# A change to a kernel

A Trainium2 kernel in raw Bass. Each change is traced through the code before it is run; then its result is given, and at the end why.

## The inputs

From the reference program:

~~~python
D_MODEL = 1024
BATCH = 1
SEQ = 512
DEPTH = 2
CHUNK = 64
Q_BLOCK = 128
EPS = 1e-6
SSD_HEAD_DIM = 64
SSD_WIDTH = D_MODEL // 2
SSD_HEADS = SSD_WIDTH // SSD_HEAD_DIM
SSD_GROUPS = 2
SSD_STATE = 64
CONV_WIDTH = 4
XBC_WIDTH = SSD_WIDTH + 2 * SSD_GROUPS * SSD_STATE
POOL_WINDOWS = (2, 4, 8, 16)
POOL_GROUPS = len(POOL_WINDOWS)
POOL_WIDTH = D_MODEL // 4
POOL_GROUP_DIM = POOL_WIDTH // POOL_GROUPS
SB_HEAD_DIM = 64
SB_WIDTH = D_MODEL // 4
SB_HEADS = SB_WIDTH // SB_HEAD_DIM
MIX_WIDTH = SSD_WIDTH + POOL_WIDTH + SB_WIDTH
IN_WIDTH = SSD_WIDTH + XBC_WIDTH + SSD_HEADS + POOL_WIDTH + 3 * SB_WIDTH
PEER_HEADS = 8
PEER_TOPK = 16
N_KEYS = 128
N_EXPERTS = N_KEYS * N_KEYS
PEER_QDIM = 256
PEER_HALF = PEER_QDIM // 2
PEER_BLOCK = 128
kernel_name = "hybrid_ssd_pool_stickbreak_peer"
_drawn_inputs = setup_inputs
def setup_inputs(seed: int = 0):
    key = jax.random.key(seed)
    ks = jax.random.split(key, 22)
    L, D = DEPTH, D_MODEL
    f32 = jnp.float32
    nrm = jax.random.normal
    dt0 = jnp.exp(jax.random.uniform(ks[9], (L, SSD_HEADS), f32,
                                     float(np.log(1e-3)), float(np.log(1e-1))))
    return {
        'x': nrm(ks[0], (BATCH, SEQ, D), f32),
        'c': nrm(ks[1], (BATCH, D), f32),
        'ada_w': nrm(ks[2], (L, D, 6 * D), f32) * (0.5 * D ** -0.5),
        'ada_b': nrm(ks[3], (L, 6 * D), f32) * 0.01,
        'mix_norm_g': 1.0 + 0.05 * nrm(ks[4], (L, D), f32),
        'ffn_norm_g': 1.0 + 0.05 * nrm(ks[5], (L, D), f32),
        'w_in': nrm(ks[6], (L, D, IN_WIDTH), f32) * D ** -0.5,
        'conv_w': nrm(ks[7], (L, CONV_WIDTH, XBC_WIDTH), f32) * CONV_WIDTH ** -0.5,
        'conv_b': nrm(ks[8], (L, XBC_WIDTH), f32) * 0.01,
        'dt_bias': dt0 + jnp.log(-jnp.expm1(-dt0)),
        'a_log': jnp.log(jax.random.uniform(ks[10], (L, SSD_HEADS), f32, 1.0, 16.0)),
        'd_skip': 1.0 + 0.05 * nrm(ks[11], (L, SSD_HEADS), f32),
        'ssd_norm_g': 1.0 + 0.05 * nrm(ks[12], (L, SSD_WIDTH), f32),
        'pool_w': nrm(ks[13], (L, POOL_GROUPS, POOL_GROUP_DIM, POOL_GROUP_DIM), f32) * POOL_GROUP_DIM ** -0.5,
        'pool_scale': 1.0 + 0.1 * nrm(ks[14], (L, POOL_WIDTH), f32),
        'w_out': nrm(ks[15], (L, MIX_WIDTH, D), f32) * MIX_WIDTH ** -0.5,
        'peer_wq': nrm(ks[16], (L, D, PEER_HEADS * PEER_QDIM), f32) * D ** -0.5,
        'peer_keys': nrm(ks[17], (L, PEER_HEADS, 2, N_KEYS, PEER_HALF), f32) * PEER_HALF ** -0.5,
        'peer_u': nrm(ks[18], (L, N_EXPERTS, D), f32) * D ** -0.5,
        'peer_v': nrm(ks[19], (L, N_EXPERTS, D), f32),
        'final_norm_g': 1.0 + 0.05 * nrm(ks[20], (D,), f32),
    }
def setup_inputs(seed=0):
    import zlib
    import numpy as np
    out = dict(_drawn_inputs(seed))
    spreads = {}
    factors = {'conv_b': 3.489}
    for name, (base, spread) in spreads.items():
        noise = np.random.default_rng([zlib.crc32(name.encode()), seed]).standard_normal(out[name].shape)
        drawn = base * np.exp(spread * noise) if base else spread * noise
        out[name] = jnp.asarray(drawn.astype(out[name].dtype))
    for name, factor in factors.items():
        out[name] = (out[name] * factor).astype(out[name].dtype)
    return out
~~~

## The kernel

This version passes the check below. Parts that the changes do not touch are left out, as marked.

~~~python
from contextlib import ExitStack
import concourse.bass as bass
from concourse import mybir
F32 = mybir.dt.float32
F32R = mybir.dt.float32r
F16 = mybir.dt.float16
BF16 = mybir.dt.bfloat16
U32 = mybir.dt.uint32
ALU = mybir.AluOpType
ACT = mybir.ActivationFunctionType
AX = mybir.AxisListType
P = 128
LAYERS = 2
D = 1024
KT = D // P
T = 512
# ... lines 17 to 28 left out
N_KEYS = 128
# ... lines 30 to 32 left out
EV0 = U0 + N_KEYS
STREAM = EV0 + N_KEYS
TAKEN = EV0
assert EV0 % 2 == 0 and U0 % 2 == 0 and WQ0 % 2 == 0 and OUT0 % 2 == 0
PAD = 16
PJW = PAD + T
ADA_SETS = 3
ADA_COLS = 2 * D
ADA_GROUPS = ADA_COLS // T
ADA_SLOTS = 3
# ... lines 43 to 48 stand in the diff
HK = PH * TOPK
assert HK == P
PAIR_BOXES = ((0, 1, 16), (1, 4, 8), (4, 8, 4), (8, 16, 1))
PAIRS = sum((b - a) * w for a, b, w in PAIR_BOXES)
assert all(any(a <= i < b and j < w for a, b, w in PAIR_BOXES) for i in range(TOPK) for j in range(TOPK)
           if (i + 1) * (j + 1) <= TOPK)
EXTRA = 32
SLOTS = P // EXTRA
TG = P + EXTRA
TD = T - TG
RAWS = 3
GROUP = 4
GROUPS = N_KEYS // GROUP
# ... lines 62 to 66 left out
QUAD = 4
# ... lines 68 to 79 left out
DOUBLE = [*range(7, 72, 8), 75]
# ... lines 81 to 91 left out
def quads_of(n):
# ... lines 93 to 95 left out
    first = i + len([d for d in DOUBLE if d < i])
# ... lines 97 to 109 left out
UG = HK + EXTRA
GATHERS = 2 * UG
# ... lines 112 to 156 left out
class Steps:
    def __init__(self, eng, sem, settled=None):
        self.eng, self.sem, self.settled, self.n = eng, sem, settled, 0
    def settle(self):
        self.eng.sem_inc(self.settled, 1)
    def mark(self, ins):
        ins.then_inc(self.sem, 1)
        self.n += 1
        return self.n
    def link(self, ins):
        ins.then_inc(self.sem, 1)
        self.n += 1
        self.eng.wait_ge(self.sem, self.n)
def build(nc, xT, cT, final_g, adaw, wst, params, keysT, u_0, u_1, v_0, v_1, g_dram, a_dram, outT):
    u_rows, v_rows = (u_0, u_1), (v_0, v_1)
    ctx = ExitStack()
    with ctx:
        def sb(name, shape, dt=F32, where=ctx):
            return where.enter_context(nc.sbuf_tensor(name, shape, dt))
        def sem(name):
            return ctx.enter_context(nc.semaphore(name))
        ident = sb("ident", [P, P])
# ... lines 179 to 187 left out
        token_of = sb("token_of", [P, EXTRA])
# ... lines 189 to 192 left out
        mod = sb("mod", [P, 6, KT])
        mod_raw = sb("mod_raw", [P, 6 * KT])
        gs = sb("gs", [P, 2, KT])
        over_h = ExitStack()
        vacc = sb("vacc", [P, D], where=over_h)
        vacc2 = sb("vacc2", [P, D], where=over_h)
# ... lines 199 to 206 left out
        w_hi = [sb(f"w_hi{s}", [P, KT, P], F32R) for s in range(2)]
        w_lo = [sb(f"w_lo{s}", [P, KT, P], F32R) for s in range(2)]
        tiny = sb("tiny", [P, 16, 32])
# ... lines 210 to 212 left out
        dt_sum = tiny[:, 0, 24:32]
        def ada_place(n):
            late = n - ADA_CHUNKS
            if ADA_SLOTS <= late < GAP_ADA:
                rows = 4 * (late - ADA_SLOTS)
                return pj[:, rows:rows + 4, :].rearrange("p a t -> p (a t)")[:, 0:ADA_COLS]
            if n < 3 or n >= ADA_CHUNKS:
                return ada_buf[:, n % ADA_SLOTS, :]
            if n < 6:
                return first_ada[:, n - 3, :]
            if n < KT:
                rows = Z0 if n == 6 else Q0
                return pj[:, rows:rows + 4, :].rearrange("p a t -> p (a t)")[:, 0:ADA_COLS]
            if n % 2 == 0:
                return nrm[:, :, :].rearrange("p a t -> p (a t)")
            if n < 2 * KT:
                return pj[:, Q0:Q0 + 4, :].rearrange("p a t -> p (a t)")[:, 0:ADA_COLS]
            return h32[:, 0:4, :].rearrange("p a t -> p (a t)")
# ... lines 231 to 357 left out
        c_hi = [c_hi_first[:, 0, :], c_hi_first[:, 1, :], c_hi_late[:, 0, :], c_hi_late[:, 1, :]]
        c_lo = [c_lo_first[:, 0, :]] + [c_lo_late[:, s, :] for s in range(3)]
# ... lines 360 to 363 left out
        ada_row = [sb(f"ada_row{s}", [P, T], where=late) for s in range(2)]
        late.close()
        def row_place(n):
            return h32[:, 5 + n, :] if n in (1, 2) else ada_row[n % 2][:, :]
# ... lines 368 to 372 left out
        banks = ctx.enter_context(nc.psum_tensor("banks", [P, 8, T], F32))
        bank = [banks[:, i, :] for i in range(8)]
        s_const = sem("const_ready")
# ... lines 376 to 379 left out
        s_par = sem("params_in")
        s_keys = sem("keys_in")
        s_ada0 = [sem(f"first_ada_in{k}") for k in range(KT)]
        s_ada = [sem(f"ada_in{s}") for s in range(ADA_SLOTS)]
        s_gap = [sem(f"gap_ada_in{s}") for s in range(GAP_ADA - ADA_SLOTS)]
# ... lines 385 to 392 stand in the diff
        s_wh = sem("w_hi_ready")
        s_wl = sem("w_lo_ready")
        s_tile = sem("tile_done")
        s_high = sem("w_hi_used")
        s_taken = sem("tile_taken")
# ... lines 398 to 401 left out
        s_rows = sem("root_rows_done")
        s_x = sem("x_updated")
        s_nrm = sem("normed_ready")
# ... lines 405 to 488 left out
        s_gd = sem("gathered_used")
# ... lines 490 to 497 left out
        s_chi = sem("coef_hi_ready")
        s_coef = sem("coef_ready")
        s_out = sem("out_sum_done")
        s_fin = sem("result_ready")
        s_ret = sem("result_stored")
        def ada_sem(n):
            if n < KT:
                return s_ada0[n], 16
            in_gap = lambda m: ADA_SLOTS <= m - ADA_CHUNKS < GAP_ADA
            if in_gap(n):
                return s_gap[n - ADA_CHUNKS - ADA_SLOTS], 16
            s = n % ADA_SLOTS
            return s_ada[s], 16 * len([m for m in range(s, n + 1, ADA_SLOTS) if m >= KT and not in_gap(m)])
# ... lines 511 to 520 left out
        def _(sp):
            sp.dma_start(cond[:, :], cT).then_inc(s_cin, 16)
            for h in range(2):
                half = slice(h * KT // 2, (h + 1) * KT // 2)
                sp.dma_start(x[:, half, :], xT[:, half, :]).then_inc(s_in[h], 16)
            def load_w(l, n):
                g = l * STREAM + n
                if g >= RAWS:
                    sp.wait_ge(s_wh, g - RAWS + 1)
                    sp.wait_ge(s_wl, g - RAWS + 1)
# ... lines 531 to 534 left out
            def load_acts(l, g):
                s = g % 2
                if g >= 3:
                    sp.wait_ge(s_cp, l * N_KEYS + (g - 1) * GROUP)
# ... lines 539 to 541 left out
            def load_gates(l, g):
                s = g % 2
                rows = row_of(g * GROUP)
                if g >= 2:
                    sp.wait_ge(s_cp, l * N_KEYS + (g - 1) * GROUP)
# ... lines 547 to 550 left out
            for k in range(KT):
                sp.dma_start(ada_place(k), adaw[0, k]).then_inc(s_ada0[k], 16)
# ... lines 553 to 588 left out
        def _(pool):
            pool.memset(ones[:, :], 1.0).then_inc(s_const, 1)
            pool.memset(ident[:, :], 0.0).then_inc(s_const, 1)
            pool.memset(tri_le[:, :], 1.0).then_inc(s_const, 1)
            pool.memset(ge_first[:, :], -1.0).then_inc(s_const, 1)
            pool.memset(tri_lt[:, :], 1.0).then_inc(s_const, 1)
            pool.iota(iota[:, :], pattern=[[1, P]], base=0, channel_multiplier=0,
                      allow_small_or_imprecise_dtypes=True).then_inc(s_const, 1)
            pool.iota(inv_count[:, :, :], pattern=[[0, 2], [1, PAD]], base=1, channel_multiplier=0,
                      allow_small_or_imprecise_dtypes=True).then_inc(s_const, 1)
            pool.wait_ge(s_const, 7)
            pool.affine_select(out=ident[:, :], in_=ident[:, :], compare_op=ALU.not_equal, fill=1.0,
                               base=0, pattern=[[-1, P]], channel_multiplier=1).then_inc(s_const, 1)
            pool.affine_select(out=tri_le[:, :], in_=tri_le[:, :], compare_op=ALU.is_ge, fill=0.0,
                               base=0, pattern=[[1, P]], channel_multiplier=-1).then_inc(s_const, 1)
            pool.affine_select(out=neg_ge[:, :], in_=ge_first[:, :], compare_op=ALU.is_ge, fill=0.0,
                               base=0, pattern=[[-1, P]], channel_multiplier=1).then_inc(s_const, 1)
            pool.affine_select(out=tri_lt[:, :], in_=tri_lt[:, :], compare_op=ALU.is_gt, fill=0.0,
                               base=0, pattern=[[1, P]], channel_multiplier=-1).then_inc(s_const, 1)
# ... lines 608 to 614 stand in the diff
                    pool.wait_ge(s_adat, n - ADA_SLOTS + 1)
                if n == 2 * KT + 1:
                    pool.wait_ge(s_dtg, 1)
                pool.dma_start(ada_place(n), adaw[l, c]).then_inc(ada_sem(n)[0], 16)
            for c in range(KT, ADA_CHUNKS):
                load_ada(0, c)
            def lo(l, n):
                g = l * STREAM + n
                pool.wait_ge(s_tile, g - 1)
                pool.wait_ge(s_wh, g + 1)
                pool.tensor_tensor(w_lo[g % 2][:, :, :].rearrange("p a b -> p (a b)"), w_raw[:, g % RAWS, :],
                                   w_hi[g % 2][:, :, :].rearrange("p a b -> p (a b)").bitcast(F32),
                                   ALU.subtract).then_inc(s_wl, 1)
            def gather(l, k):
                if AHEAD_SLOTS <= k < AHEAD:
                    pool.wait_ge(s_gd, l * GATHERS + k - AHEAD_SLOTS + 1)
                if k >= AHEAD + RING:
                    pool.wait_ge(s_gd, l * GATHERS + k - RING + 1)
# ... lines 633 to 639 left out
            for l in range(LAYERS):
# ... lines 641 to 645 left out
                for n in range(POOL_LO0, POOL_LO1):
                    if n == POOL_LO0:
                        pool.wait_ge(s_wl, l * STREAM + n)
                    lo(l, n)
                    if n - U0 == POOL_GATHERS.index(max(POOL_GATHERS)):
                        if l == 0:
                            pool.wait_ge(s_adam, 2 * ADA_SETS)
# ... lines 653 to 659 left out
        def _(act):
            steps = Steps(act, s_act)
            def hi(l, n):
                g = l * STREAM + n
                if g == LAYERS * STREAM:
                    return
                act.wait_ge(s_raw[g % RAWS], (g // RAWS + 1) * 16)
                of, tile = divmod(g - 2, STREAM)
                if g >= 2 and tile >= U0:
                    act.wait_ge(s_high, of * 2 * N_KEYS + tile - U0 + 1)
                    act.wait_ge(s_wl, g - 1)
                elif g >= 2:
                    act.wait_ge(s_tile, g - 1)
                nc.scalar.activation(w_hi[g % 2][:, :, :].rearrange("p a b -> p (a b)"), w_raw[:, g % RAWS, :],
                                     ACT.Copy).then_inc(s_wh, 1)
            def norm_square(k):
                nc.scalar.activation(h32[:, k, :], x[:, k, :], ACT.Square).then_inc(s_sq, 1)
            def seed_root(psum, c, eps, sem_out):
                steps.link(nc.scalar.activation(nrm[:, 0, c], psum, ACT.Ln, bias=eps))
                nc.scalar.activation(nrm[:, 2, c], nrm[:, 0, c], ACT.Exp, scale=-0.5).then_inc(sem_out, 1)
            def norm_root(m):
                act.wait_ge(s_ssum, m + 1)
# ... lines 682 to 698 stand in the diff
            def ada_rows(at, i):
                n = at * ADA_SETS + i
                act.wait_ge(s_adat, n * KT + KT)
                if n >= 2:
                    act.wait_ge(s_adam, n - 1)
                nc.scalar.activation(row_place(n), bank[ADA_BANK[at][i]][:, :], ACT.Copy).then_inc(s_arow, 1)
            act.wait_ge(s_cin, 16)
            nc.scalar.activation(tiny[:, 0, 0:KT], cond[:, :], ACT.Silu).then_inc(s_cond, 1)
            for l in range(LAYERS):
# ... lines 708 to 711 left out
                    elif k % (KT // 2) == 0:
                        act.wait_ge(s_in[k // (KT // 2)], 16)
                    norm_square(k)
                if l == 0:
                    act.wait_ge(s_const, 16)
                norm_root(2 * l)
# ... lines 718 to 724 stand in the diff
                def conv_silu(j):
                    act.wait_ge(s_conv, l * CONVS + j + 1)
                    nc.scalar.activation(xbc[:, j, :], xbc[:, j, :], ACT.Silu).then_inc(s_xbc, 1)
                def seg_exp(tt):
                    for g in range(2):
                        act.wait_ge(s_seg, l * 8 + tt * 2 + g + 1)
# ... lines 731 to 742 left out
                def keep_high(h):
                    act.wait_ge(s_nlk, l * 4 + h + 1)
                    nc.scalar.activation(nlk_hi[h][:, :], nlk[h % 2][:, :], ACT.Copy).then_inc(s_nh, 1)
                def tile_copy(n):
                    scale = HD ** -0.5 if n in (Q0, Q0 + PAIR) else 1.0
                    nc.scalar.activation(pj[:, n, PAD:PJW], bank[n % 2][:, :], ACT.Copy, scale=scale).then_inc(s_taken, 1)
                for n in range(N_IN - 1):
                    if n == 7:
# ... lines 751 to 753 left out
                        nc.scalar.activation(tiny[:, 13, :], tiny[:, 12, :], ACT.Exp).then_inc(s_dec, 1)
# ... lines 755 to 760 left out
                    if n == 2:
                        act.wait_ge(s_dtg, l + 1)
                        nc.scalar.activation(dt_part, bank[4][:, :], ACT.Copy).then_inc(s_dtp, 1)
                    if n == 3:
                        act.wait_ge(s_dt1, l + 1)
                        nc.scalar.activation(tiny[:, 3, :], tiny[:, 2, :], ACT.Exp)
                        nc.scalar.activation(tiny[:, 4, 0:HEADS], pcol("a_log"), ACT.Exp).then_inc(s_dt2, 1)
                        act.wait_ge(s_dt3, l + 1)
                        nc.scalar.activation(tiny[:, 6, :], tiny[:, 5, :], ACT.Ln).then_inc(s_dt4, 1)
# ... lines 770 to 781 left out
                act.wait_ge(s_tile, l * STREAM + N_IN)
# ... lines 783 to 790 left out
                nc.scalar.activation(hH[:, 4:6, :], mixed[:, 4:6, :], ACT.Copy).then_inc(s_hh, 1)
                act.wait_ge(s_vt, l + 1)
                for j in range(2):
                    ins = nc.scalar.activation(v_tok[:, :, j * P:(j + 1) * P],
                                               bank[5 + j][:, :].rearrange("p (t c) -> p t c", t=NT), ACT.Copy)
                ins.then_inc(s_vtv, 1)
# ... lines 797 to 799 left out
                for g in range(2):
                    act.wait_ge(s_ymix, l * 2 + g + 1)
                    nc.scalar.activation(hH[:, 2 * g:2 * g + 2, :], mixed[:, 2 * g:2 * g + 2, :], ACT.Copy).then_inc(s_hh, 1)
# ... lines 803 to 814 left out
                nc.scalar.activation(hH[:, 6, :], mixed[:, 6, :], ACT.Copy).then_inc(s_hh, 1)
# ... lines 816 to 821 left out
                nc.scalar.activation(hH[:, 7, :], mixed[:, 7, :], ACT.Copy).then_inc(s_hh, 1)
# ... lines 823 to 835 left out
                for n in range(N_Q):
# ... lines 837 to 839 left out
                    nc.scalar.activation(qT[:, s, :], bank[s][:, :], ACT.Copy).then_inc(s_taken, 1)
# ... lines 841 to 846 left out
                for n in range(N_KEYS):
                    for q in quads_of(n):
                        act.wait_ge(s_eq, l * QUADS + q + 1)
                        for t in range(QUAD):
                            at = q * QUAD + t
                            oh = oneh[q % OH_SLOTS][:, 1, t, :]
                            ins = nc.scalar.activation(oh.bitcast(BF16), oh, ACT.Copy, scale=gate_pow[:, at:at + 1])
                        ins.then_inc(s_bp, 1)
# ... lines 855 to 858 left out
                    act.wait_ge(s_tile, l * STREAM + U0 + n + 1)
                    nc.scalar.activation(act_out[:, p % 2, n % 2, :], bank[n % 2][:, 0:TD], ACT.Gelu).then_inc(s_taken, 1)
                    if n == ROW_STOP[3] + 1:
                        act.wait_ge(s_htr2, l + 1)
                        for h in range(2):
                            nc.scalar.activation(htok2[:, h * T:(h + 1) * T], bank[3 + h][:, :], ACT.Copy).then_inc(s_htv, 1)
# ... lines 865 to 867 left out
                    for tt in range(2, NT + 1):
# ... lines 869 to 878 left out
                        nc.scalar.activation(gate_pow[:, c], bank[2][:, 2 * P + t0:3 * P], ACT.Copy).then_inc(s_idx, 1)
                    for q in quads_of(n):
# ... lines 881 to 885 left out
                        nc.scalar.activation(
                            home[:, :, i * QUAD:(i + 1) * QUAD], by_expert(q),
                            ACT.Copy, scale=2.0 ** -GATE_UP).then_inc(s_gv, 1)
# ... lines 889 to 893 left out
                    if n >= N_KEYS - 2:
                        b = n - (N_KEYS - 2)
                        act.wait_ge(s_cp, l * N_KEYS + b + 1)
                        nc.scalar.activation(c_hi[b], coef[:, b, :], ACT.Copy).then_inc(s_chi, 1)
                act.wait_ge(s_gd, l * GATHERS + UG)
                nc.scalar.activation(gcoef[:, :], gact[:, :], ACT.Gelu).then_inc(s_ga, 1)
                for b in range(N_KEYS):
                    if b + 2 < N_KEYS:
                        act.wait_ge(s_cp, l * N_KEYS + b + 3)
                        nc.scalar.activation(c_hi[(b + 2) % GROUP], coef[:, b % 2, :], ACT.Copy).then_inc(s_chi, 1)
# ... lines 904 to 911 left out
        def _(pe):
            mm = nc.tensor.matmul
            steps = Steps(pe, None, s_pset)
            def project(l, n, s, tokens=None):
                t = slice(0, T) if tokens is None else tokens
                pe.wait_ge(s_wh, l * STREAM + n + 1)
                pe.wait_ge(s_taken, l * TAKEN + n + 1)
                for a, b in ((w_hi, hH), (w_hi, hL), (w_lo, hH)):
                    if a is w_lo:
                        pe.wait_ge(s_wl, l * STREAM + n + 1)
# ... lines 922 to 925 left out
                    if b is hL and tokens is not None:
                        last.then_inc(s_high, 1)
                last.then_inc(s_tile, 1)
            def project_pair(l, n, rhs):
                pe.wait_ge(s_wh, l * STREAM + n + 2)
                pe.wait_ge(s_wl, l * STREAM + n + 2)
                pe.wait_ge(s_taken, l * TAKEN + n + 2)
                both = [(k, s) for k in range(PAIR_K) for s in range(2)]
                for k, s in both + [(k, s) for s in range(2) for k in range(PAIR_K, KT)]:
# ... lines 935 to 939 left out
                    if k == KT - 1:
                        last.then_inc(s_tile, 1)
            def norm_groups(m):
                for k in range(KT):
# ... lines 944 to 947 left out
                    for j in range(NT):
                        last = mm(bank[3][32 * j:32 * j + 32, 0:P], ones[:, 0:32], h32[:, k, j * P:(j + 1) * P],
                                  start=(k == 0), stop=(k == KT - 1))
                last.then_inc(s_ssum, 1)
            def root_rows(out, c):
                for j in range(NT):
                    last = mm(out[:, j * P:(j + 1) * P], ident[:, 32 * j:32 * j + 1].broadcast_to([P, P]),
                              nrm[:, 2, c:c + P], start=True, stop=True)
                return last
            def norm_rows(m):
                pe.wait_ge(s_nroot, m + 1)
                root_rows(bank[2], 0).then_inc(s_rows, 1)
            def unread(count):
                for _ in range(count):
                    mm(bank[5][:, 0:P], ident[:, :], ones[:, :], start=True, stop=True)
            pe.sem_inc(s_taken, 2)
# ... lines 964 to 975 stand in the diff
                        last = mm(bank[ADA_BANK[at][i]][32 * j:32 * j + 32, :],
                                  tiny[:, 0, k:k + 1].broadcast_to([P, 32]),
                                  ada_place(n)[:, j * T:(j + 1) * T], start=(k == 0), stop=(k == KT - 1))
                    last.then_inc(s_adat, 1)
                def modulation(at, i, b):
                    n = at * ADA_SETS + i
                    pe.wait_ge(s_arow, n + 1)
                    out = bank[b][:, i * 2 * KT:(i + 1) * 2 * KT].rearrange("p (j m) -> p m j", m=T // P)
                    for m in range(T // P):
# ... lines 985 to 1009 stand in the diff
                        pe.wait_ge(s_wl, 2)
                        pe.wait_ge(s_taken, 2)
                    pe.wait_ge(s_rhs, k + 1)
                    for s in range(2):
                        for a, b in ((w_hi, hH), (w_hi, hL), (w_lo, hH)):
                            last = mm(bank[s][:, :], a[s][:, k, :], b[:, k, :],
                                      start=(k == 0 and a is w_hi and b is hH),
                                      stop=(k == KT - 1 and a is w_lo))
                        if k == KT - 1:
                            last.then_inc(s_tile, 1)
                if l == 0:
                    pe.wait_ge(s_const, 11)
                    unread(10)
                    norm_groups(0)
# ... lines 1024 to 1036 stand in the diff
                    norm_groups(2 * l)
                    unread(8)
                    norm_rows(2 * l)
                    unread(10)
                    project_pair(l, 0, l * RHS_PARTS)
                dta = tiny[:, 7, :].rearrange("p (t h) -> p t h", t=NT)
                def dt_groups():
                    pe.wait_ge(s_h32, l + 1)
                    w_dt = PCOL["w_dt"][0]
                    for k in range(KT):
                        last = mm(bank[4][32 * (k % 4):32 * (k % 4) + 32, :],
# ... lines 1048 to 1050 left out
                def dt_tokens():
                    pe.wait_ge(s_dtp, l + 1)
                    if l == 0:
                        pe.wait_ge(s_const, 16)
                    for tt in range(NT):
                        last = mm(bank[4][:, tt * HEADS:(tt + 1) * HEADS], dt_part[:, tt * P:(tt + 1) * P], dt_sum,
                                  start=True, stop=True)
                    last.then_inc(s_dtm, 1)
                def decay_sums():
                    pe.wait_ge(s_dta, l + 1)
                    mm(bank[5][:, 64:96], tri_le[:, :], tiny[:, 7, :], start=True, stop=True)
                    mm(bank[5][:, 96:128], ones[:, :], tiny[:, 7, :], start=True, stop=True).then_inc(s_acs, 1)
# ... lines 1063 to 1225 left out
                def out_blocks(o, first, ks, t0):
                    for k in range(len(ks)):
                        b = o * len(ks) + k
                        t, c = OUT0 + t0 + b // KT, b % KT
                        if c == 0 or k == 0:
                            pe.wait_ge(s_wh, l * STREAM + t + 1)
                            pe.wait_ge(s_wl, l * STREAM + t + 1)
# ... lines 1233 to 1236 left out
                        if c == KT - 1:
                            last.then_inc(s_tile, 1)
# ... lines 1239 to 1267 left out
                if l == 0:
                    pe.wait_ge(s_arow, ADA_SETS)
# ... lines 1270 to 1374 left out
                def gate_quad(u):
                    oh = oneh[u % OH_SLOTS]
                    for t in range(QUAD):
                        for part in range(2):
                            last = mm(by_expert(u)[:, :, t], oh[:, 2 + part, t, :], oh[:, 1, t, :].bitcast(BF16),
# ... lines 1380 to 1394 left out
                    for u in quads_of(n):
                        pe.wait_ge(s_oh, l * QUADS + u + 1)
                        pe.wait_ge(s_bp, l * QUADS + u + 1)
                        pe.wait_ge(s_gv, l * QUADS + u + 1)
                        gate_quad(u)
# ... lines 1400 to 1406 stand in the diff
                        if first and k < 2:
                            pe.wait_ge(s_taken, l * TAKEN + TAKEN + 1 + k)
                        mm(bank[k][:, TG:T], w_hi[j % 2][:, k, :], c_hi[j], start=first, stop=False)
                    pe.wait_ge(s_coef, l * N_KEYS + b + 1)
                    for k in range(KT):
                        last = mm(bank[k][:, TG:T], w_hi[j % 2][:, k, :], c_lo[j], start=False, stop=False)
# ... lines 1413 to 1426 stand in the diff
                for j in range(GROUP):
                    v_block(j, j, first=(j == 0))
# ... lines 1429 to 1436 stand in the diff
        @block.vector
        def _(dve):
            steps = Steps(dve, s_dve, s_dset)
            link = steps.link
            v = nc.vector
            def lo(l, n):
                g = l * STREAM + n
                if g == LAYERS * STREAM:
                    return
                if g >= 2:
                    dve.wait_ge(s_tile, g - 1)
                dve.wait_ge(s_wh, g + 1)
                v.tensor_tensor(w_lo[g % 2][:, :, :].rearrange("p a b -> p (a b)"), w_raw[:, g % RAWS, :],
                                w_hi[g % 2][:, :, :].rearrange("p a b -> p (a b)").bitcast(F32),
                                ALU.subtract).then_inc(s_wl, 1)
# ... lines 1452 to 1455 left out
            def normed(m):
                dve.wait_ge(s_root, m + 1)
                inv_root(bank[3][:, 0:P], D, slice(0, P)).then_inc(s_nroot, 1)
            def modulated(l, which):
                def scaled(k):
                    v.scalar_tensor_tensor(h32[:, k, :], x[:, k, :], gs[:, which, k:k + 1], bank[2][:, :],
                                           ALU.mult, ALU.mult).then_inc(s_nrm, 1)
                dve.wait_ge(s_rows, 2 * l + which + 1)
                scaled(0)
                scaled(1)
                for k in range(KT):
                    dve.wait_ge(s_hh, l * HI_PARTS + (which * (KT + 5) + k + 1))
                    v.scalar_tensor_tensor(hL[:, k, :], h32[:, k, :], mod[:, 3 * which, k:k + 1],
                                           hH[:, k, :].bitcast(F32), ALU.add, ALU.subtract).then_inc(s_rhs, 1)
                    if k + 2 < KT:
# ... lines 1471 to 1490 stand in the diff
            dve.wait_ge(s_const, 11)
            for j, p0, w in ((0, 0, 2), (0, 64, 4), (1, 0, 8), (1, 64, 16)):
                ins = v.tensor_scalar(inv_count[p0:p0 + 64, j, :], inv_count[p0:p0 + 64, j, :], float(w), None, ALU.min)
            ins.then_inc(s_const, 1)
            dve.wait_ge(s_const, 12)
            v.reciprocal(inv_count[:, :, :], inv_count[:, :, :]).then_inc(s_const, 1)
            dve.wait_ge(s_const, 13)
            v.reduce_sum(dt_sum, ident[:, :].rearrange("p (j r) -> p r j", j=4)[:, 0:HEADS, :], AX.X).then_inc(s_const, 1)
            v.reduce_sum(slot_of[:, :], ident[:, :].rearrange("p (s j) -> p s j", s=SLOTS), AX.X)
            v.reduce_sum(token_of[:, :], ident[:, :].rearrange("p (s j) -> p j s", s=SLOTS), AX.X)
            rank = iota[:, 0:TOPK]
            part = [tiny[:, 1 + i, 0:TOPK] for i in range(3)]
# ... lines 1503 to 1507 left out
            v.memset(eps_x, D * EPS).then_inc(s_const, 1)
            v.memset(eps_y, 2 * P * EPS).then_inc(s_const, 1)
# ... lines 1510 to 1516 left out
                link(v.tensor_tensor(m1, mod_raw[:, 0:2 * KT], pcol("ada_b")[:, 0:2 * KT], ALU.add))
                link(v.scalar_tensor_tensor(gs[:, 0, :], mod[:, 1, :], 1.0, pcol("g_mix"), ALU.add, ALU.mult))
                link(v.tensor_scalar(gs[:, 0, :], gs[:, 0, :], float(D) ** 0.5, None, ALU.mult))
            for l in range(LAYERS):
# ... lines 1521 to 1533 left out
                for k in range(KT):
                    ins = v.tensor_scalar(h32[:, k, :], h32[:, k, :], mod[:, 0, k:k + 1], None, ALU.add)
                ins.then_inc(s_h32, 1)
# ... lines 1537 to 1587 left out
                def cb_masked():
                    for g in range(2):
                        dve.wait_ge(s_cb, l * 2 + g + 1)
                        v.tensor_tensor(cbm[:, g, :, :], bank[5 - 2 * g][:, :].rearrange("p (t c) -> p t c", t=NT),
                                        tri_le[:, :].unsqueeze(1).broadcast_to([P, NT, P]), ALU.mult).then_inc(s_cbv, 1)
# ... lines 1593 to 1609 left out
                def scan_matrix(tt):
# ... lines 1611 to 1614 left out
                    for g in range(2):
                        dve.wait_ge(s_exp, l * 8 + tt * 2 + g + 1)
                        v.tensor_tensor(smat[:, g, :].rearrange("p (h c) -> p h c", h=4),
                                        seg[:, g, :].rearrange("p (h c) -> p h c", h=4),
                                        cbm[:, g, tt, :].unsqueeze(1).broadcast_to([P, 4, P]), ALU.mult).then_inc(s_sm, 1)
                def scan_taken(tt):
                    dve.wait_ge(s_y, l * NT + tt + 1)
                    if tt < NT - 1:
                        for g in range(2):
# ... lines 1624 to 1626 left out
                            if tt == 0:
                                ins = v.tensor_copy(st, gain)
                            else:
                                total = tiny[r, 13, tt * HEADS + 4 * g:tt * HEADS + 4 * g + 4].unsqueeze(2).broadcast_to([64, 4, HD])
                                link(v.tensor_tensor(st, st, total, ALU.mult))
                                ins = v.tensor_tensor(st, st, gain, ALU.add)
                            if g == 1:
                                ins.then_inc(s_st, 1)
                    if tt == 0:
                        v.tensor_copy(y_tok[:, tt, :], bank[3][:, :]).then_inc(s_yv, 1)
                    else:
                        for g in range(2):
                            c = slice(g * 256, (g + 1) * 256)
                            ins = v.tensor_tensor(heads(y_tok[:, tt, c]), heads(bank[4 + g][:, c]),
# ... lines 1641 to 1643 left out
                def zs_from(h, places, rows):
                    for i in rows:
                        b, o = places[i]
                        ins = v.tensor_copy(zs[h][:, O4[i]:O4[i] + W4[i]], bank[b][:, o:o + W4[i]])
# ... lines 1648 to 1652 left out
                for n in range(N_IN):
# ... lines 1654 to 1673 left out
                    if n == 13:
                        dve.wait_ge(s_pm, l + 1)
                        for j in range(2):
                            ins = v.tensor_scalar(mixed[:, 4 + j, :], bank[2 + 4 * j][:, :], pcol("pool_scale")[:, j:j + 1], None, ALU.mult)
                        ins.then_inc(s_pmv, 1)
# ... lines 1679 to 1702 left out
                    if n == 11:
                        link(v.tensor_tensor(pool_a[:, 1, 15:], pool_c[:, 1, 15:], pool_c[:, 1, 7:PJW - 8], ALU.add))
                        for p0, j, src in ((0, 1, pool_c), (64, 1, pool_a)):
                            ins = averaged(p0, j, src)
# ... lines 1707 to 1746 left out
                def y_root():
                    dve.wait_ge(s_yroot, l + 1)
                    inv_root(bank[1][:, 0:2 * P], 2 * P, slice(P, 3 * P)).then_inc(s_ynroot, 1)
                def y_normed(g):
                    dve.wait_ge(s_yrows, l * 2 + g + 1)
                    for j in (2 * g, 2 * g + 1):
                        ins = v.scalar_tensor_tensor(mixed[:, j, :], xbc[:, j, :], ssd_g[:, j:j + 1],
# ... lines 1754 to 1784 left out
                link(v.tensor_tensor(m2, sums[:, 2 * KT:6 * KT], pcol("ada_b")[:, 2 * KT:6 * KT], ALU.add))
# ... lines 1786 to 1847 left out
                for n in range(N_Q + 1):
                    first = second = 0
                    if n < N_Q - 1:
                        lo(l, WQ0 + n + 3)
                    if n < N_Q:
                        dve.wait_ge(s_sc, l * N_Q + n + 3)
                        steps.settle()
                        first = mark(each(lambda tt: v.max(topv[:, tt, n, 0:8], scored(n, tt))))
                    if n >= 2:
                        dve.wait_ge(s_dve, listed)
                        first = mark(index_rows(n - 2))
# ... lines 1859 to 1881 left out
                def gather_v(k):
# ... lines 1883 to 1886 left out
                    if k in (0, HK):
                        ins = v.tensor_scalar(acc[:, :], row, gcoef[:, k:k + 1], None, ALU.mult)
                    else:
                        dve.wait_ge(s_gd, n)
                        ins = v.scalar_tensor_tensor(acc[:, :], row, gcoef[:, k:k + 1], acc[:, :],
# ... lines 1892 to 1910 left out
                def parts_of(c):
                    a = c.start // QUAD >= PARTS0
                    q = slice(c.start // QUAD - PARTS0 * a, c.stop // QUAD - PARTS0 * a)
                    hi, lo = gate_parts[a][:, q, 0, :, :], gate_parts[a][:, q, 1, :, :]
# ... lines 1915 to 1931 left out
                def first_rows(tt):
                    ti = topi[:, tt:tt + 1, :, :].rearrange("p t (h i) k -> p (t h) i k", i=2)
                    link(v.tensor_copy(row_at, ti[:, :, 0, :]))
                    v.tensor_copy(step_at[:, :, 0:1], ti[:, :, 0, 0:1])
                    link(v.tensor_tensor(step_at[:, :, 1:TOPK], ti[:, :, 0, 1:TOPK], row_at[:, :, 0:TOPK - 1], ALU.subtract))
                    v.tensor_copy(row_at, ti[:, :, 1, :])
                def candidates(tt):
# ... lines 1939 to 1941 left out
                    for a, b, w in PAIR_BOXES:
                        box = [P, PH, b - a, w]
                        ins = v.tensor_tensor(cand[:, :, o:o + (b - a) * w].rearrange("p h (a b) -> p h a b", b=w),
# ... lines 1945 to 1972 left out
                def picked(tt, a):
                    at, of, op, rows = ((first_at, pair_start[:, :], ALU.is_ge, step_at),
# ... lines 1975 to 1977 left out
                    for ranks, w in boxes:
                        box = [P, PH, 8, w]
                        ins = v.tensor_tensor(pk4[:, :, ranks, 0:w], by_rank(at)[:, :, ranks].unsqueeze(3).broadcast_to(box),
                                              of[:, 0:w].unsqueeze(1).unsqueeze(1).broadcast_to(box), op)
                    link(ins)
                    for ranks, w in boxes:
                        ins = v.tensor_tensor(pk4[:, :, ranks, 0:w], pk4[:, :, ranks, 0:w],
# ... lines 1985 to 1988 left out
                    for ranks, w in boxes:
                        ins = v.reduce_sum(by_rank(route[:, a, :])[:, :, ranks], pk4[:, :, ranks, 0:w], AX.X)
                    link(ins)
                def gated(tt):
# ... lines 1993 to 1996 left out
                    ins = v.tensor_tensor(gate.rearrange("p (h k) -> p h k", h=PH), bestv[:, :, :],
# ... lines 1998 to 2002 left out
                    else:
                        ins.then_inc(s_rt, 1)
# ... lines 2005 to 2016 left out
                if l == 0:
                    dve.wait_ge(s_adam, 2 * ADA_SETS)
# ... lines 2019 to 2060 left out
                def coef_low(b):
                    dve.wait_ge(s_chi, l * N_KEYS + b + 1)
                    v.tensor_tensor(c_lo[b % GROUP], coef[:, b % 2, :], c_hi[b % GROUP].bitcast(F32),
                                    ALU.subtract).then_inc(s_coef, 1)
# ... lines 2065 to 2067 left out
                dve.wait_ge(s_wl, l * STREAM + POOL_LO1)
# ... lines 2069 to 2111 left out
                for k in range(KT):
                    if k < KT - 1:
                        dve.wait_ge(s_out, l * (KT - 1) + k + 1)
                    else:
                        dve.wait_ge(s_tile, l * STREAM + STREAM)
# ... lines 2117 to 2122 left out
            dve.wait_ge(s_rows, 2 * LAYERS + 1)
# ... lines 2124 to 2126 left out
def kernel(**inputs):
# ... lines 2128 to 2132 left out
    def cols(v, n=KT):
        return v.reshape(L, n, P).transpose(0, 2, 1)
    def tiles(w):
        return w.reshape(L, KT, P, -1, P).transpose(0, 3, 2, 1, 4)
# ... lines 2137 to 2143 left out
    blocks = a["w_out"].reshape(L, KT, P, KT, P).transpose(0, 3, 1, 2, 4)
    def out_tiles(ks):
        b = blocks[:, :, ks.start:ks.stop].reshape(L, len(ks), KT, P, P)
        return b.transpose(0, 1, 3, 2, 4)
    w_dt = w_in[:, :, dt0:dt0 + HEADS].reshape(L, KT, P, HEADS).transpose(0, 2, 1, 3).reshape(L, P, KT * HEADS)
    u = a["peer_u"].reshape(L, N_KEYS, N_KEYS, KT, P).transpose(0, 2, 4, 3, 1)
    ev = a["peer_v"].reshape(L, N_KEYS, N_KEYS, D).transpose(0, 2, 1, 3).reshape(L, N_KEYS, P, KT, P)
    ev = ev[:, [row_of(b) for b in range(N_KEYS)]]
# ... lines 2152 to 2158 stand in the diff
        pw[:, j // 2, o:o + 64, o:o + 64] = a["pool_w"][:, j]
    wide = lambda v: np.broadcast_to(v[:, None, :], (L, P, HEADS))
    packed = {
        "ada_b": cols(a["ada_b"], 48), "g_mix": cols(a["mix_norm_g"]), "g_ffn": cols(a["ffn_norm_g"]),
        "conv_w": a["conv_w"].reshape(L, 4, 6, P).transpose(0, 3, 2, 1).reshape(L, P, 24),
        "conv_b": cols(a["conv_b"], 6), "ssd_g": cols(a["ssd_norm_g"], 4), "pool_scale": cols(a["pool_scale"], 2),
        "d_skip": cols(np.repeat(a["d_skip"], HD, axis=1), 4), "dt_bias": wide(a["dt_bias"]), "a_log": wide(a["a_log"]),
        "w_dt": w_dt, "pool_w": pw.transpose(0, 2, 1, 3).reshape(L, P, 2 * P),
    }
    arrays = {
        "xT": a["x"][0].T.reshape(KT, P, T).transpose(1, 0, 2),
        "cT": a["c"][0].reshape(KT, P).T,
        "final_g": a["final_norm_g"].reshape(KT, P).T,
        "adaw": ada, "wst": stream,
        "params": np.concatenate([packed[n] for n, _ in PARAMS], axis=2),
        "keysT": a["peer_keys"].transpose(0, 4, 1, 2, 3).reshape(L, P, SEGS, N_KEYS),
# ... lines 2175 to 2186 left out
~~~

## The check

Each version is built for the chip and then run in the instruction-level simulator with its race detector on. The run must end, and the outputs must be finite and agree with the reference within bounds. A version can fail by a data race, a semaphore race, a deadlock, NaN or inf, wrong values, a read of memory that it has not written, or a refusal by the build. The simulator fills memory that was never written with NaN and refuses most reads of bytes that still belong to an earlier tile.

## Change 1, to the kernel above

~~~diff
--- before.py
+++ after.py
@@ -43,6 +43,7 @@
 ADA_CHUNKS = ADA_SETS * KT
 ADA_BANK = ((7, 7, 7), (5, 6, 7))
 ADA_BLOCK = ADA_COLS // KT
+ADA_FOUR = ADA_BLOCK // 4
 SEGS = 16
 PH = 8
 TOPK = 16
@@ -385,8 +386,6 @@
         s_adat = sem("ada_chunks_multiplied")
         s_arow = sem("ada_rows_taken")
         s_adam = sem("modulation_done")
-        s_brow = sem("first_rows_of_block_taken")
-        s_bmod = sem("first_modulation_of_block_done")
         s_modr = sem("next_modulation_taken")
         s_mod = sem("mod_ready")
         s_raw = [sem(f"w_raw_in{s}") for s in range(RAWS)]
@@ -608,7 +607,8 @@
             def load_ada(l, c):
                 n = l * ADA_CHUNKS + c
                 if n == KT:
-                    pool.wait_ge(s_nrm, KT)
+                    pool.wait_ge(s_rows, 1)
+                    pool.wait_ge(s_adat, KT - 1)
                 if n > KT and n < ADA_CHUNKS:
                     pool.wait_ge(s_adat, n - 1)
                 elif ADA_CHUNKS <= n < ADA_CHUNKS + ADA_SLOTS or n >= ADA_CHUNKS + GAP_ADA:
@@ -682,17 +682,8 @@
                 seed_root(bank[3][:, 0:P], slice(0, P), eps_x, s_root)
             def root_table():
                 nc.scalar.preload_act_table_set("natural_log_exp_and_others")
-            def first_rows(k):
-                act.wait_ge(s_adat, k + 1)
-                if k >= 2:
-                    act.wait_ge(s_bmod, k - 1)
-                half = slice(k % 2 * ADA_BLOCK, (k % 2 + 1) * ADA_BLOCK)
-                nc.scalar.activation(ada_row[k % 2][:, 0:ADA_BLOCK], bank[7][:, half],
-                                     ACT.Copy).then_inc(s_brow if k < KT - 1 else s_arow, 1)
             def normed_hi(l, which):
                 for k in range(KT):
-                    if l == 0 and which == 0 and k >= 1:
-                        first_rows(k)
                     act.wait_ge(s_nrm, l * 2 * KT + (which * KT + k + 1))
                     nc.scalar.activation(hH[:, k, :], h32[:, k, :], ACT.Identity,
                                          bias=mod[:, 3 * which, k:k + 1]).then_inc(s_hh, 1)
@@ -718,7 +709,6 @@
                 if l > 0:
                     hi(l, 1)
                 else:
-                    first_rows(0)
                     hi(0, 0)
                     hi(0, 1)
                 normed_hi(l, 0)
@@ -964,12 +954,16 @@
             pe.sem_inc(s_scv, 2)
             pe.sem_inc(s_sc, 2)
             pe.sem_inc(s_gv, 2)
+            pe.sem_inc(s_arow, 1)
+            pe.sem_inc(s_adam, 1)
             pe.wait_ge(s_cond, 1)
             for l in range(LAYERS):
                 def ada_chunk(at, c):
                     n = at * ADA_CHUNKS + c
                     i, k = c // KT, c % KT
-                    if at == 0 and i >= 1 and k == 0:
+                    if at == 0 and i == 1 and k == 0:
+                        pe.wait_ge(s_nrm, KT)
+                    if at == 0 and i == 2 and k == 0:
                         pe.wait_ge(s_arow, i)
                     pe.wait_ge(*ada_sem(n))
                     for j in range(ADA_GROUPS):
@@ -985,25 +979,14 @@
                         ins = mm(out[:, m, :], row_place(n)[:, m * P:(m + 1) * P], ident[:, 0:P:P // ADA_GROUPS], start=True, stop=True)
                     ins.then_inc(s_adam, 1)
                 def first_block(k):
-                    pe.wait_ge(*ada_sem(k))
-                    if k >= 2:
-                        pe.wait_ge(s_brow, k - 1)
+                    pe.wait_ge(s_ada0[k], 16)
                     for c in range(KT):
-                        last = mm(bank[7][32 * (c % 4):32 * (c % 4) + 32, k % 2 * ADA_BLOCK:(k % 2 + 1) * ADA_BLOCK],
-                                  tiny[:, 0, c:c + 1].broadcast_to([P, 32]),
-                                  ada_place(k)[:, c * ADA_BLOCK:(c + 1) * ADA_BLOCK], start=(c < 4), stop=(c >= 4))
+                        for g in range(4):
+                            o = c * ADA_BLOCK + g * ADA_FOUR
+                            last = mm(bank[7][32 * g:32 * g + 32, k * ADA_FOUR:(k + 1) * ADA_FOUR],
+                                      tiny[:, 0, c:c + 1].broadcast_to([P, 32]),
+                                      ada_place(k)[:, o:o + ADA_FOUR], start=(c == 0), stop=(c == KT - 1))
                     last.then_inc(s_adat, 1)
-                def first_columns(k):
-                    if k < KT - 1:
-                        pe.wait_ge(s_brow, k + 1)
-                    else:
-                        pe.wait_ge(s_arow, 1)
-                    if k == 0:
-                        pe.wait_ge(s_const, 16)
-                    for m in range(2):
-                        last = mm(bank[4][:, m * KT + k:m * KT + k + 1], ada_row[k % 2][:, m * P:(m + 1) * P],
-                                  dt_sum[:, 0:1], start=True, stop=True)
-                    last.then_inc(s_bmod if k < KT - 1 else s_adam, 1)
                 def first_pair(k):
                     if k == 0:
                         pe.wait_ge(s_wh, 2)
@@ -1024,13 +1007,11 @@
                     unread(4)
                     first_block(0)
                     norm_rows(0)
-                    unread(3)
-                    first_columns(0)
-                    unread(8)
+                    unread(6)
+                    first_block(1)
                     for k in range(KT):
-                        if k + 1 < KT:
-                            first_block(k + 1)
-                            first_columns(k + 1)
+                        if k + 2 < KT:
+                            first_block(k + 2)
                         first_pair(k)
                     ada_chunk(0, KT)
                 else:
@@ -1400,7 +1381,7 @@
                 with pe.Fori(GATE1 // 2, N_KEYS // 2) as i:
                     for j in range(2):
                         u_tile(i * 2 + j, j)
-                def v_block(b, j, first=False, final=False):
+                def v_block(b, j, first=False):
                     pe.wait_ge(s_wh, l * STREAM + b + (EV0 + 1))
                     pe.wait_ge(s_chi, l * N_KEYS + b + 1)
                     for k in (2, 3, 4, 5, 6, 7, 0, 1) if first else range(KT):
@@ -1413,14 +1394,24 @@
                     last.then_inc(s_high, 1)
                     pe.wait_ge(s_wl, l * STREAM + b + (EV0 + 1))
                     for k in range(KT):
-                        last = mm(bank[k][:, TG:T], w_lo[j % 2][:, k, :], c_hi[j], start=False, stop=final)
-                        if final:
-                            if k == 0:
-                                pe.wait_ge(s_gd, (l + 1) * GATHERS)
-                            nc.tensor.transpose(bank[k][:, 0:P], vacc[:, k * P:(k + 1) * P], ident[:, :])
-                            last = mm(bank[k][:, P:TG], vacc2[:, k * P:(k + 1) * P], token_of[:, :], start=True, stop=True)
-                            if k < KT - 1:
-                                last.then_inc(s_out, 1)
+                        last = mm(bank[k][:, TG:T], w_lo[j % 2][:, k, :], c_hi[j], start=False, stop=False)
+                    last.then_inc(s_tile, 1)
+                def last_block(b, j):
+                    pe.wait_ge(s_wh, l * STREAM + b + (EV0 + 1))
+                    pe.wait_ge(s_chi, l * N_KEYS + b + 1)
+                    pe.wait_ge(s_coef, l * N_KEYS + b + 1)
+                    pe.wait_ge(s_wl, l * STREAM + b + (EV0 + 1))
+                    for k in range(KT):
+                        mm(bank[k][:, TG:T], w_hi[j % 2][:, k, :], c_hi[j], start=False, stop=False)
+                        high = mm(bank[k][:, TG:T], w_hi[j % 2][:, k, :], c_lo[j], start=False, stop=False)
+                        mm(bank[k][:, TG:T], w_lo[j % 2][:, k, :], c_hi[j], start=False, stop=True)
+                        if k == 0:
+                            pe.wait_ge(s_gd, (l + 1) * GATHERS)
+                        nc.tensor.transpose(bank[k][:, 0:P], vacc[:, k * P:(k + 1) * P], ident[:, :])
+                        last = mm(bank[k][:, P:TG], vacc2[:, k * P:(k + 1) * P], token_of[:, :], start=True, stop=True)
+                        if k < KT - 1:
+                            last.then_inc(s_out, 1)
+                    high.then_inc(s_high, 1)
                     last.then_inc(s_tile, 1)
                 pe.wait_ge(s_gv, l * QUADS + QUADS + 2)
                 pe.wait_ge(s_gd, l * GATHERS + HK)
@@ -1429,8 +1420,9 @@
                 with pe.Fori(1, GROUPS - 1) as g:
                     for j in range(GROUP):
                         v_block(g * GROUP + j, j)
-                for j in range(GROUP):
-                    v_block(N_KEYS - GROUP + j, j, final=(j == GROUP - 1))
+                for j in range(GROUP - 1):
+                    v_block(N_KEYS - GROUP + j, j)
+                last_block(N_KEYS - 1, GROUP - 1)
             norm_groups(2 * LAYERS)
             unread(8)
             norm_rows(2 * LAYERS)
@@ -1471,20 +1463,25 @@
                         scaled(k + 2)
             def first_modulated():
                 ada_b, g_mix = pcol("ada_b"), pcol("g_mix")
-                dve.wait_ge(s_rows, 1)
-                for k in range(KT):
-                    if k < KT - 1:
-                        dve.wait_ge(s_bmod, k + 1)
-                    else:
-                        dve.wait_ge(s_adam, 1)
-                    v.tensor_scalar(mod[:, 0, k:k + 1], bank[4][:, k:k + 1], ada_b[:, k:k + 1], None,
-                                    ALU.add)
-                    link(v.scalar_tensor_tensor(gs[:, 0, k:k + 1], bank[4][:, KT + k:KT + k + 1],
+                def first_scaled(k):
+                    dve.wait_ge(s_adat, k + 1)
+                    for m in range(2):
+                        o = k * ADA_FOUR + m * EXTRA
+                        ins = v.tensor_tensor_reduce(tiny[:, 9 + m, :], bank[7][:, o:o + EXTRA], token_of[:, :], 1.0, 0.0,
+                                                     ALU.mult, ALU.add, tiny[:, 8, 2 * k + m:2 * k + m + 1])
+                    link(ins)
+                    v.tensor_scalar(mod[:, 0, k:k + 1], tiny[:, 8, 2 * k:2 * k + 1], ada_b[:, k:k + 1], None, ALU.add)
+                    link(v.scalar_tensor_tensor(gs[:, 0, k:k + 1], tiny[:, 8, 2 * k + 1:2 * k + 2],
                                                 ada_b[:, KT + k:KT + k + 1], g_mix[:, k:k + 1], ALU.add, ALU.mult))
                     v.scalar_tensor_tensor(h32[:, k, :], x[:, k, :], gs[:, 0, k:k + 1], bank[2][:, :],
                                            ALU.mult, ALU.mult).then_inc(s_nrm, 1)
-                    if k == 0:
-                        lo(0, 1)
+                dve.wait_ge(s_const, 16)
+                dve.wait_ge(s_rows, 1)
+                first_scaled(0)
+                lo(0, 1)
+                for k in range(KT):
+                    if k + 1 < KT:
+                        first_scaled(k + 1)
                     dve.wait_ge(s_hh, k + 1)
                     v.scalar_tensor_tensor(hL[:, k, :], h32[:, k, :], mod[:, 0, k:k + 1],
                                            hH[:, k, :].bitcast(F32), ALU.add, ALU.subtract).then_inc(s_rhs, 1)
@@ -2152,7 +2149,8 @@
     stream = np.concatenate([tiles(w_cols), out_tiles(range(0, EARLY_K)), out_tiles(range(EARLY_K, KT)), tiles(a["peer_wq"]), u, ev],
                             axis=1).reshape(L, STREAM, P, D)
     ada = a["ada_w"].reshape(L, KT, P, ADA_SETS, ADA_COLS).transpose(0, 3, 1, 2, 4).reshape(L, ADA_CHUNKS, P, ADA_COLS)
-    ada[0, 0:KT] = a["ada_w"][0][:, 0:ADA_COLS].reshape(KT, P, 2, KT, P).transpose(3, 1, 0, 2, 4).reshape(KT, P, ADA_COLS)
+    first = a["ada_w"][0][:, 0:ADA_COLS].reshape(KT, P, 2, KT, 4, EXTRA)
+    ada[0, 0:KT] = first.transpose(3, 1, 0, 4, 2, 5).reshape(KT, P, ADA_COLS)
     pw = np.zeros((L, 2, P, P), np.float32)
     for j in range(4):
         o = 64 * (j % 2)
~~~

### Trace

1. Hunks in order.
   - `ADA_FOUR` = 256 // 4 = 64.
   - `s_brow` and `s_bmod` are dropped.
   - `load_ada` at n = 8 waits on `s_rows` 1 and `s_adat` 7 instead of `s_nrm` 8.
   - ACT loses `first_rows`.
   - PE presets `s_arow` and `s_adam` by 1. `ada_chunk` waits `s_nrm` 8 at i = 1 and `s_arow` 2 at i = 2.
   - `first_block` writes bank 7, 64 columns per k, all four quadrants. `first_columns` (bank 4) goes.
   - The PE order becomes block 0, rows, `unread(6)`, block 1, then block k+2 before pair k.
   - `v_block` loses `final`, and `last_block` is new, over banks 0 to 7.
   - DVE gets `first_scaled`, reading bank 7 with `token_of` and writing `tiny` rows 8, 9 and 10.
   - The host relays `ada[0, 0:8]`.

2. Host layout. The axes of `first` are (c, p, m, k, g, e), and `transpose(3, 1, 0, 4, 2, 5)` gives k, p, c, g, m, e. A column is therefore c·256 + g·64 + m·32 + e. PE reads `o = c * ADA_BLOCK + g * ADA_FOUR`, 64 wide, which holds m = 0 and m = 1 for quarter g. The output in quadrant g at columns k·64 to k·64+63 has the same shape, [32, 64]. k = 7 ends at column 511, inside the bank.

3. Accumulation. For each k, c = 0 starts and c = 7 stops, with four groups open at once. Do they clear each other's bits? They lie in four different quadrants, and the Trainium skill's PSUM page has the start flag clear bits per bank × written quadrant. Block k+1's start clears only bits of block k, whose sum is finished, and its data stays. The values hold.

4. Extraction. `token_of` reduces `ident` over s, so it is 1 where p % 32 = j. Partition 32g+e thus picks column e of its 32, which is model column 32g+e = p: the shift for m = 0, the scale for m = 1. For k = 7, m = 1, o = 480 and the read ends at 511. `token_of` is written before `eps_x` and `eps_y`. `s_const` counts 11, 12, 13, 14 (`dt_sum`), 15, 16, and `dve.wait_ge(s_const, 16)` covers it.

5. Operands of the reduce: one PSUM input, one SBUF input, fp32 throughout, which the VectorE rules allow. `link(ins)` waits on the second reduce before `tiny[:, 8, ...]` is read. ScalarE and VectorE queues are strict FIFO, and the first reduce precedes the linked one. Other users of `tiny` rows 8 to 10 are partly left out; printed early users are rows 0 to 3.

6. Presets. `s_arow` used to get its first count from `first_rows(7)` and `s_adam` from `first_columns(7)`. Now PE gives both. `ada_rows` n = 1 brings `s_arow` to 2, which `modulation` with i = 1 (n + 1 = 2) and `ada_chunk` with i = 2 both wait for. `ada_rows` n = 2 waits `s_adam` 1, the preset; its destination `h32[:, 7, :]` differs from n = 1's `h32[:, 6, :]`. The totals of 2 × ADA_SETS still come out, and no wait is left unreachable.

7. Pool's n = 8 load goes into `nrm`. The reader of `nrm` is `root_rows`, whose last matmul raises `s_rows` to 1, so the new wait orders it. n = 9 reuses the `pj[:, Q0:Q0 + 4]` of n = 7 and waits `s_adat` 8, after block 7.

8. Could the order hang? PE: B0, B1, B2, pair 0, B3, pair 1, ..., B7, pair 5, pair 6, pair 7. DVE: scaled 0, lo 1, scaled 1, hL 0, scaled 2, hL 1. Scaled 2 needs `s_adat` 3, which B2 gives before pair 0. Scaled 7 needs B7, behind pair 4, which needs `s_rhs` 5; hL 4 is issued before scaled 6's successor. Every wait looks backwards, so no cycle.

9. `ada_chunk(0, KT)` overwrites bank 7 with start. `pe.wait_ge(s_nrm, KT)` comes after all reduces, since each `s_nrm` increment follows the `link`. Closed for that chunk.

10. Waits removed with `first_columns`. Before, PE passed `s_brow` k+1 in `first_columns(k)` before issuing `first_block(k + 1)`, so ACT had finished reading bank 7 when PE wrote it again. Now `first_block` waits only on `pe.wait_ge(s_ada0[k], 16)`. Does anything order the DVE read of bank 7 for block k against PE's block k+1?
    - k = 0: DVE reads columns 0 to 63 after `s_adat` 1 and `s_rows` 1. PE runs `unread(6)` into bank 5 and goes to `first_block(1)`, columns 64 to 127 of bank 7. The six matmuls are a delay, not a wait.
    - k = 1: block 1 ends with `s_adat` 2. `if k + 2 < KT` issues `first_block(2)` at once, before `first_pair(0)` and its `s_rhs` wait. DVE starts `first_scaled(1)` on `s_adat` 2 and reads columns 64 to 127 over all 128 partitions while PE writes columns 128 to 191 of the same bank in all four quadrants.
    - Middle, k = 4: `first_block(5)` follows pair 3, which needed `s_rhs` 4. DVE then does `first_scaled(4)` ahead of waiting for hh 4 in order; `s_rhs` 4 comes from hL 3, which DVE issues after scaled 4. So that read is over before block 5, but block 5 was the block after it.

11. Correction to the middle case: pair 3 waits `s_rhs` 4, given by hL 3, behind `first_scaled(4)`; block 6 follows pair 3 (k + 2 = 5 precedes pair 3). Block 5 precedes pair 3 and follows pair 2, which needs `s_rhs` 3, from hL 2, behind scaled 3 only. So scaled 4's read and block 5's write are unordered too. The same holds up to scaled 6 against block 7; scaled 7 meets no block.

12. Do disjoint columns excuse it? The PSUM page says a TensorE write and a VectorE read in one bank × quadrant collide even at disjoint columns, and the guard must be by bank × quadrant. At k = 1 no semaphore stands between them, and the release signal for the read is the very end of the previous block.

13. `last_block`. Per bank k: three products, then transpose and the `vacc2` matmul, then `s_out`. The start of the transpose comes after `stop=True`, so no open sum is lost. DVE reads bank k while PE works on k+1. `high.then_inc(s_high, 1)` now falls behind the `s_gd` wait; the old `s_tile` count already did, and hi of the next layer's tile 1 is the consumer. It waits `s_wl` of the last tile, which exists. Whether ACT holds something DVE's gathers need behind it sits in lines left out; `hi(l, 1)` at the next layer's start suggests none.

14. Weighing. Layout, sums, counts and order hold. The fault is bank 7: PE writes block k+1 while DVE reduces block k, unordered from k = 0 and overlapping from k = 1 if the chunk has landed. The doubt is whether the detector judges by bank or only by bytes, since the bytes are disjoint. The forecast is a PSUM bank conflict on bank 7 in layer 0's first modulation.

Verdict before the run: it fails with a data race (chance of passing: 39 in 100).

### Result

The version failed with a data race.

~~~text
PsumBankConflict: PSUM bank conflict (core 0): PE WRITE(banks) and the earlier DVE READ(banks) both use PSUM bank 7, partitions 0-31, and nothing orders them: the earlier instruction is DVE instruction #27 and engine PE is only synchronized with DVE instructions through #23.
Prior Instruction I-19251 : DVE TENSOR_TENSOR_REDUCE out=[dt.float32@tiny_set+320:[[512, 128], [1, 32]], dt.float32@tiny_set+257:[[512, 128], [1, 1]]] in=[dt.float32@banks_set+3616:[[4096, 128], [1, 32]], dt.float32@token_of_set:[[32, 128], [1, 32]], 0, 1] isa_opcode=174 verify=True op_name=TENSOR_TENSOR_REDUCE rd1_en=True subdim=0 shape=CustomDveShape.TTSS imm2=0.0 row=1 perf_max=0 stateful=False 
Current Instruction I-10808 :  PE Matmult wait:S[first_ada_in1]>=16 out=[dt.float32@banks_set+3648:[[4096, 32], [1, 64]]] in=[dt.float32@ada_buf_set+2048:[[6144, 128], [1, 64]], dt.float32@tiny_set:[[512, 128], [0, 32]]] start_tensor_calc=True stop_tensor_calc=False tile_size=(128, 32) tile_position=(0, 0) 
~~~

## Trying a fix

Steps 10 to 12 found this fault. PE's `Matmult` after `first_ada_in1` writes at 3648 = 7 · 512 + 64, block 1's first columns; DVE instruction #27 reads at 3616, block 0's scale columns. PE knows DVE only through #23. Alternating banks plus a wait two blocks back supplies the order and keeps the lookahead.

~~~diff
--- before.py
+++ after.py
@@ -981,8 +981,10 @@
                 def first_block(k):
                     pe.wait_ge(s_ada0[k], 16)
+                    if k >= 2:
+                        pe.wait_ge(s_nrm, k - 1)
                     for c in range(KT):
                         for g in range(4):
                             o = c * ADA_BLOCK + g * ADA_FOUR
-                            last = mm(bank[7][32 * g:32 * g + 32, k * ADA_FOUR:(k + 1) * ADA_FOUR],
+                            last = mm(bank[4 if k % 2 else 7][32 * g:32 * g + 32, k * ADA_FOUR:(k + 1) * ADA_FOUR],
                                       tiny[:, 0, c:c + 1].broadcast_to([P, 32]),
                                       ada_place(k)[:, o:o + ADA_FOUR], start=(c == 0), stop=(c == KT - 1))
@@ -1468,5 +1470,5 @@
                     for m in range(2):
                         o = k * ADA_FOUR + m * EXTRA
-                        ins = v.tensor_tensor_reduce(tiny[:, 9 + m, :], bank[7][:, o:o + EXTRA], token_of[:, :], 1.0, 0.0,
+                        ins = v.tensor_tensor_reduce(tiny[:, 9 + m, :], bank[4 if k % 2 else 7][:, o:o + EXTRA], token_of[:, :], 1.0, 0.0,
                                                      ALU.mult, ALU.add, tiny[:, 8, 2 * k + m:2 * k + m + 1])
                     link(ins)
~~~

Blocks k and k+1 now use different banks, and block k waits `s_nrm` k-1, raised after both reduces of block k-2. Those reduces need no later block, so no cycle forms. Bank 4 served the removed `first_columns` in this period, and `dt_groups` writes it only after `s_h32`; `ada_chunk` reaches bank 7 after `s_nrm` 8. The remaining risk is a hidden second fault, such as another user of `tiny` rows 8 to 10. Passing is likely. Chance of passing: 80 in 100.

The patched version passed the check.

The run confirms that alternating banks 7 and 4 with the `s_nrm` wait passes; it was not run on a chip. The patch cures the fault and keeps the lookahead, giving up only that block 2 now waits for `first_scaled(0)`. For k of 3 and above the added wait is spare: `first_pair(k - 3)` already needs `s_rhs` k-2, which DVE gives after `first_scaled(k - 2)`. The run shows no second fault.

## Why change 1 failed

The rule that decides the case, on the Trainium skill's PSUM page, is that a guard goes by bank × quadrant, so disjoint columns do not excuse the pair. Before the change ACT read bank 7, and `pe.wait_ge(s_brow, k + 1)` in `first_columns(k)` held PE before `first_block(k + 1)`.

A chip is exposed too: that page says an overlapping TensorE write and VectorE read raise an error and give mostly wrong read data. Whether these two overlap in time on a chip was not tested.

The trace in hindsight. Steps 10 to 12 decided it: step 10 saw that PE's wait for the bank 7 reader went with `first_columns`, and its k = 0 case is the reported pair.

One false step: step 10's middle case says "`first_block(5)` follows pair 3, which needed `s_rhs` 4". Block 5 is issued at loop k = 3, before pair 3, so it follows pair 2, which needed `s_rhs` 3. Step 11 puts this right, with scaled 4 against block 5 unordered.

The failing run settles step 14's doubt, since the detector reported disjoint bytes in one bank. Steps 5 and 13 rested partly on left-out lines, about other users of `tiny` and what ACT holds behind `s_high`. The failing run did not settle them; the patched version passed with both parts in place.

To carry over. When a removed stage was the one that read a PSUM bank, find which wait told PE that the read was over, and whether PE now waits for a signal that comes after the new reader's read before it next writes that bank. Here DVE did raise `s_nrm` after its reads; what was missing was PE's wait before the next block. Judge this by bank and quadrant, not by columns.
